# A change to a kernel

A Trainium2 kernel in raw Bass. Each change is traced through the code before it is run; then its result is given, and at the end why.

## The inputs

From the reference program:

~~~python
D_MODEL = 1024
BATCH = 1
SEQ = 1024
DEPTH = 1
ML_H = 4
ML_HD = D_MODEL // 8
ML_W = ML_H * ML_HD
ML_CONV = 4
ML_CHUNK = 64
ATT_H = 8
ATT_KV = 2
ATT_HD = 64
ATT_W = ATT_H * ATT_HD
WINDOW = 128
ATT_BLOCK = WINDOW
ROPE_THETA = 10000.0
MIX_W = ML_W + ATT_W
IN_COLS = 4 * ML_W + 2 * ML_H + ATT_W + 2 * ATT_KV * ATT_HD
D_FF = 2816
FFN_CONV = 3
N_MOD = 6
RMS_EPS = 1e-6
HEAD_DIM = 64
N_Q_HEADS = 8
N_KV_HEADS = 2
Q_PER_KV = N_Q_HEADS // N_KV_HEADS
ATTN_WIDTH = N_Q_HEADS * HEAD_DIM
KV_WIDTH = N_KV_HEADS * HEAD_DIM
ROPE_PAIRS = HEAD_DIM // 4
Q_BLOCK = 128
POOL_WINDOWS = (2, 4, 8, 16)
N_POOL_GROUPS = len(POOL_WINDOWS)
POOL_WIDTH = D_MODEL - ATTN_WIDTH
POOL_GROUP_DIM = POOL_WIDTH // N_POOL_GROUPS
MIX_WIDTH = ATTN_WIDTH + POOL_WIDTH
IN_WIDTH = ATTN_WIDTH + 2 * KV_WIDTH + POOL_WIDTH
D_FF_2 = ((8 * D_MODEL // 3 + 255) // 256) * 256
GRID_W = 64
EPS = 1e-6
_drawn_inputs = setup_inputs
def setup_inputs(seed=0):
    out = dict(first_inputs(seed))
    for name, value in second_inputs(seed + 1).items():
        if name != "x":
            out[name + "_2"] = value
    return out
def setup_inputs(seed=0):
    import zlib
    import numpy as np
    out = dict(_drawn_inputs(seed))
    spreads = {}
    factors = {'pre_mix_g': 3.751,
     'ml_conv_b': 8.0,
     'ml_i_b': 200.0,
     'ml_norm_g': 7.46,
     'attn_sinks': 8.0,
     'attn_norm_g': 4.042,
     'post_mix_g': 3.787,
     'pre_ffn_g': 2.773,
     'ffn_conv_b': 6.994,
     'post_ffn_g': 3.962,
     'norm1_g_2': 2.774,
     'q_norm_g_2': 8.0,
     'k_norm_g_2': 8.0,
     'pool_b_2': 6.442,
     'pool_scale_2': 3.127,
     'norm2_g_2': 7.709}
    for name, (base, spread) in spreads.items():
        noise = np.random.default_rng([zlib.crc32(name.encode()), seed]).standard_normal(out[name].shape)
        drawn = base * np.exp(spread * noise) if base else spread * noise
        out[name] = __import__('jax').numpy.asarray(drawn.astype(out[name].dtype))
    for name, factor in factors.items():
        out[name] = (out[name] * factor).astype(out[name].dtype)
    return out
~~~

## The kernel

This version passes the check below. Parts that the changes do not touch are left out, as marked.

~~~python
import math
from contextlib import ExitStack
import concourse.bass as bass
from concourse import mybir
F32 = mybir.dt.float32
F32R = mybir.dt.float32r
ALU = mybir.AluOpType
ACT = mybir.ActivationFunctionType
AX = mybir.AxisListType
P = 128
D = 1024
T = 1024
DK = D // P
NB = T // P
HALF = 512
FF = 2816
FT = FF // P
ML_H = 4
ML_W = ML_H * P
GATE_COL = 4 * ML_W
EPS = 1e-6
NEG = -1e30
SC = 0.125
RING = 4
RAW = 2
# ... lines 26 to 29 left out
T_FF = T_OUT + DK
T_IN2 = T_FF + 4
# ... lines 32 to 48 left out
    def __init__(self, off, i=None, per=0):
        self.off, self.i, self.per = off, i, per
# ... lines 51 to 54 left out
    def half(self, mul=1, add=0):
        return At(self.off // 2, self.i, self.per // 2).val(mul, add)
# ... lines 57 to 66 left out
class Chain:
    def __init__(self, eng, sem, start):
        self.eng, self.sem, self.n, self.box = eng, sem, start[0], start
    def step(self, ins):
        ins.then_inc(self.sem, 1)
        self.n += 1
        self.box[0] = self.n
    def wait(self, back=0):
        if self.n - back > 0:
            self.eng.wait_ge(self.sem, self.n - back)
    def link(self, ins):
        self.step(ins)
        self.wait()
def block_kernel(nc, a, out):
    ctx = ExitStack()
    with ctx:
        def sb(name, shape, dt=F32):
            return ctx.enter_context(nc.sbuf_tensor(name, shape, dt))
        sems, cleared = {}, []
        def sem(name):
            if name not in sems:
                sems[name] = cleared.pop() if cleared else ctx.enter_context(nc.semaphore(name))
            return sems[name]
# ... lines 90 to 97 left out
        par = sb("par", [P, 384])
        mod = sb("mod", [P, 48])
        coef = sb("coef", [P, 48])
# ... lines 101 to 107 stand in the diff
        with nc.sbuf_tensor("selF", [P, ML_H, P], F32) as select_rows, nc.sbuf_tensor("bandR", [P, 2, 2 * P], F32R) as bandR, \
             nc.sbuf_tensor("gateR", [P, 2, DK, 64], F32R) as gateR, nc.sbuf_tensor("gateF", [P, DK, 64], F32) as gateF:
            pass
        selF = select_rows[0:ML_H, :, :]
        shared = sb("shared", [P, 2560])
        raw = sb("raw", [P, RAW, D])
        with nc.sbuf_tensor("row_hi", [P, RING * D], F32) as row_hi:
            pass
        whi = sb("whi", [P, RING, D], F32R)
        with nc.sbuf_tensor("row_lo", [P, RING * D], F32) as row_lo:
            pass
        wlo = sb("wlo", [P, RING, D], F32R)
# ... lines 120 to 125 left out
        cbuf = sb("cbuf", [P, 4, T])
# ... lines 127 to 147 left out
        x_park = nc.dram_tensor("x_park", (P, DK, T), F32, kind="Internal").ap()
        spill = nc.dram_tensor("spill", (P, 6, T), F32, kind="Internal").ap()
        q_parts = nc.dram_tensor("query_parts", (P, NB, 4, 2, P), F32, kind="Internal").ap()
        loaded = [sem("weights_loaded0"), sem("weights_loaded1")]
        hi_done, lo_done = sem("weights_hi"), sem("weights_lo")
# ... lines 153 to 157 left out
        def load(sp, w, src):
            sp.wait_ge(hi_done, w.val(add=1))
            sp.wait_ge(lo_done, w.val(add=1))
            dst = raw[:, w.off % RAW, :]
# ... lines 162 to 175 stand in the diff
            if part == 0:
                act.wait_ge(gate, n)
            else:
                act.wait_ge(used, w.val(add=1))
            nc.scalar.activation(whi[:, w.off % RING, cols_], raw[:, w.off % RAW, cols_], ACT.Copy)\
              .then_inc(done if part == 0 else hi_done, 1)
        def split_lo_half(dve, w, part, ready, n, done):
            cols_ = slice(part * HALF, (part + 1) * HALF)
            if part == 0:
                dve.wait_ge(ready, n)
            else:
                dve.wait_ge(hi_done, w.val(add=1 + RAW))
            nc.vector.tensor_tensor(wlo[:, w.off % RING, cols_], raw[:, w.off % RAW, cols_],
                                    whi[:, w.off % RING, cols_].bitcast(F32), ALU.subtract)\
              .then_inc(done if part == 0 else lo_done, 1)
        def multiplied(eng, w):
            eng.wait_ge(used, w.val(add=1 + RING))
# ... lines 193 to 213 left out
        def product(pe, acc, w):
            s = w.off % RING
            pe.wait_ge(lo_done, w.val(add=1 + RAW))
# ... lines 217 to 225 left out
        def half(h):
            return slice(h * HALF, (h + 1) * HALF)
        def product_by_tiles(pe, acc, w, between, passed=None):
            s = w.off % RING
            pe.wait_ge(lo_done, w.val(add=1 + RAW))
# ... lines 231 to 289 left out
        par_in = ar(68, 3, P)
        band = gateF[:, :, :].rearrange("p a b -> p (a b)").rearrange("p (b k) -> p b k", b=2)
        csil, sinks, qg, kg = small[:, 0:8], small[:, 8:16], small[:, 16:17], small[:, 17:18]
        qg_scaled = coef[:, 36:37]
        gbias, eps, sinks_in, csig = small[:, 18:19], small[:, 19:20], small[:, 24:32], small[:, 32:40]
        s_par, s_small, s_c = sem("params_loaded"), sem("small_loaded"), sem("c_loaded")
# ... lines 296 to 321 left out
        class Norm:
# ... lines 323 to 338 left out
            def act_rstd(self, act, r):
                nc.scalar.activation(self.rstd[r], self.sums[r], ACT.Ln, bias=eps, scale=1.0 / D).then_inc(self.log_done, 1)
                act.wait_ge(self.log_done, r + 1)
                nc.scalar.activation(self.rstd[r], self.rstd[r], ACT.Exp, scale=-0.5).then_inc(self.rstd_done, 1)
            def act(self, act):
# ... lines 344 to 353 left out
                for k in range(DK):
                    act.wait_ge(self.scaled, last * DK + k + 1)
                    if self.shift is None:
                        ins = nc.scalar.activation(hhi[:, k, :], cbuf[:, k % 2, :], ACT.Copy)
                    else:
                        ins = nc.scalar.activation(hhi[:, k, :], cbuf[:, k % 2, :], ACT.Identity, bias=self.shift(k))
                    ins.then_inc(self.op_hi, 1)
                if self.park:
                    act.wait_ge(self.parked, 16)
            def pe(self, pe):
                if self.rounds == 2:
                    for k in range(DK):
                        pe.wait_ge(self.sq_done, k + 1)
                        sum_squares(self.sums[1], cbuf[:, k % 2, :], k == 0, k == DK - 1).then_inc(self.sum_done, 1)
            def pe_pair(self, pe, w, u0):
                pair_products(pe, w, self.op_lo, u0)
            def dve(self, dve):
                src, y, last = self.src, self.y, self.rounds - 1
# ... lines 372 to 385 left out
                for k in range(DK + 1):
# ... lines 387 to 392 left out
                    if k >= 1:
                        j = k - 1
                        dve.wait_ge(self.op_hi, j + 1)
                        if self.shift is None:
                            ins = nc.vector.tensor_tensor(hlo[:, j, :], cbuf[:, j % 2, :],
                                                          hhi[:, j, :].bitcast(F32), ALU.subtract)
                        else:
                            ins = nc.vector.scalar_tensor_tensor(
                                out=hlo[:, j, :], in0=cbuf[:, j % 2, :], scalar=self.shift(j),
                                in1=hhi[:, j, :].bitcast(F32), op0=ALU.add, op1=ALU.subtract)
                        ins.then_inc(self.op_lo, 1)
                if self.park:
                    dve.wait_ge(self.parked, 16)
        norm_mix = Norm("norm_mix", xt, lambda k: coef_col(0, k), lambda k: mod[:, k:k + 1], given=x_sums)
        with nc.Block("setup") as block:
# ... lines 408 to 414 stand in the diff
                def select(view, pattern, base, mult, fill=1.0, op=ALU.not_equal):
                    ch.link(nc.gpsimd.affine_select(out=view, in_=view, compare_op=op, fill=fill, base=base,
                                                    pattern=pattern, channel_multiplier=mult))
                select(identF[:, :], [[-1, P]], 0, 1)
                select(causal[:, :], [[1, P]], 0, -1, fill=NEG, op=ALU.is_ge)
# ... lines 420 to 429 stand in the diff
                ch.link(nc.gpsimd.memset(band[:, 0, 0:P], NEG))
                nc.gpsimd.memset(small[:, 20:21], 0.0).then_inc(consts, 1)
            @block.sync
            def _(sp):
# ... lines 434 to 441 left out
                    if n >= len(ada_slots):
                        sp.wait_ge(ada_added, n - len(ada_slots) + 1)
                    ada_load(n)
# ... lines 445 to 454 stand in the diff
                for g in range(2):
                    src = a["w_in"][0].rearrange("(k p) c -> p k c", p=P)[:, :, GATE_COL + 4 * g:GATE_COL + 4 * g + 4]
                    sp.dma_start(gateF[:, :, 32 * g:32 * g + 4], src).then_inc(gate_loaded, 16)
                for w in range(RAW, 4):
                    load(sp, At(w), tile_source(At(w)))
            @block.tensor
            def _(pe):
                pe.sem_inc(used, RING)
                pe.wait_ge(s_pool, 10)
                pe.wait_ge(s_c, 16)
                nc.tensor.transpose(c_turned, c_in, identF[0:DK, 0:DK]).then_inc(c_done, 1)
# ... lines 466 to 470 left out
                def turn(k):
                    if k >= 2:
                        pe.wait_ge(x_copied, k - 1)
                    for b in range(NB):
                        if k == 0 and b % 4 == 0:
                            pe.wait_ge(s_x[b // 4], 16)
                        mm = nc.tensor.transpose(down[k % 2][:, b * P:(b + 1) * P], xin[:, b, k * P:(k + 1) * P],
                                                 identF[:, :])
                    mm.then_inc(x_turned, 1)
# ... lines 480 to 498 left out
            def _(act):
# ... lines 500 to 505 left out
                for name, k in PAR_ROWS:
                    if not name.startswith("pad"):
                        src = srcs[name] if name in srcs else a[name].rearrange("a (j p) -> (a j) p", p=P)
                        act.dma_start(par_in[r % P:r % P + k, r // P, :], src).then_inc(s_par, 16)
                    r += k
                act.sem_inc(hi_done, RAW)
# ... lines 512 to 517 left out
                nc.scalar.activation(identR[:, :], identF[:, :], ACT.Copy).then_inc(consts, 1)
                nc.scalar.activation(bandR[:, :, :], band, ACT.Copy).then_inc(consts, 1)
# ... lines 520 to 529 left out
            def _(dve):
                dve.sem_inc(lo_done, RAW)
                dve.wait_ge(c_sig, 1)
                ch = Chain(dve, s_dve, dve_n)
# ... lines 534 to 536 left out
                for n in range(ADA_FIRST * DK):
# ... lines 538 to 545 left out
                    if n == 12:
                        dve.wait_ge(par_copied, 1)
                        dve.wait_ge(ada_reduced, 1)
                        ch.link(modulate(0, up[1][:, 0:DK]))
                for w in range(AHEAD):
                    split_lo(dve, At(w))
                dve.wait_ge(ada_reduced, 2)
                ch.link(modulate(1, up[1][:, HALF:HALF + DK]))
# ... lines 554 to 562 stand in the diff
                self.scaled_y, self.keep, self.back_parts = scaled_y, keep, back_parts
                self.shifted = sem(name + "_shifted") if keep is not None and shift is not None else None
                self.src, self.gain, self.shift, self.full = src, gain, shift, full
                self.y, self.y_gain, self.x_in, self.x_back = y, y_gain, x_in, x_back
                self.rounds = 2 if y is not None else 1
# ... lines 568 to 584 left out
            def count(self, r, k, h, first):
# ... lines 586 to 589 left out
                at = max(full, first)
# ... lines 591 to 599 left out
            def square(self, act, r, k, h, src):
# ... lines 601 to 605 left out
                nc.scalar.activation(cbuf[:, self.slot(r, k), tok], src[:, tok], ACT.Square).then_inc(self.squared[r], 1)
# ... lines 607 to 609 left out
            def add_squares(self, pool, r, h, ks):
                for k in ks:
# ... lines 612 to 616 left out
                    nc.gpsimd.tensor_tensor(total, total, cbuf[:, self.slot(r, k), tok], ALU.add).then_inc(self.added[r], 1)
            def pe_sums(self, pe, r, h):
                first = self.n_total(r)
                pe.wait_ge(self.added[r], self.n_added(r, first - 1, h))
# ... lines 621 to 652 left out
            def dve_operands(self, dve, h, ks):
                tok, n0 = half(h), h * DK
                for k in ks:
# ... lines 656 to 663 left out
                    if k >= 1:
                        j = k - 1
                        dve.wait_ge(self.op_hi, n0 + j + 1)
                        if self.shift is None or self.shifted:
                            ins = nc.vector.tensor_tensor(hlo[:, j, tok], self.operand(j, tok),
# ... lines 669 to 674 left out
            def act_operands(self, act, h, ks):
                tok = half(h)
                for k in ks:
# ... lines 678 to 682 left out
                    if self.shift is None or self.shifted:
                        ins = nc.scalar.activation(hhi[:, k, tok], self.operand(k, tok), ACT.Copy)
                    else:
                        ins = nc.scalar.activation(hhi[:, k, tok], self.operand(k, tok), ACT.Identity, bias=self.shift(k))
# ... lines 687 to 746 left out
        tables_in, raw_copied, rotated, rope_step = (sem("rope1_" + x) for x in ("tables", "copied", "rotated", "steps"))
        query_hi, query_lo = sem("query_hi"), sem("query_lo")
        hi_stored = [sem("query_hi_stored0"), sem("query_hi_stored1")]
        query_hi_of = [ar(16, T).bitcast(F32R), ar(20, T).bitcast(F32R)]
        def store_query(dma, j, lo, part, sem_):
            for b in range(2):
                dma.dma_start(q_parts[64 * lo:64 * lo + 64, :, j, b, :],
                              part[64 * b:64 * b + 64, :].rearrange("p (n t) -> p n t", t=P)).then_inc(sem_, 16)
# ... lines 755 to 773 left out
        def tok(c):
            return slice(c * P, (c + 1) * P)
        def exponents(dve, c):
            dve.wait_ge(rows_in[c // 2], 16)
            nc.vector.tensor_tensor(row_bc[:, :, tok(c)], row_bc[:, :, tok(c)],
                                    causal[:, :].unsqueeze(1).to_broadcast([P, ML_H, P]), ALU.add).then_inc(masked, 1)
        def exponentials(act, c):
            act.wait_ge(masked, c + 1)
# ... lines 782 to 787 stand in the diff
            sp.dma_start(sin_1, a["rope"][:, 1, :]).then_inc(tables_in, 16)
            for t in range(4, N_IN + 4):
                load(sp, At(t), tile_source(At(t)))
                for n in late_at(t - 2):
# ... lines 792 to 795 left out
                        sp.wait_ge(gains_stored, 16)
                        sp.wait_ge(g_pe, 1)
                    if n >= LATE:
# ... lines 799 to 804 stand in the diff
                    for c in range(0, NB, 2):
                        two = slice(c * P, (c + 2) * P)
                        sp.dma_start(row_bc[:, :, two], rows_dram[:, two].partition_broadcast(P))\
# ... lines 808 to 811 left out
        def in_pe(pe):
            norm_mix.pe_pair(pe, 0, 0)
            pe.wait_ge(gate_hi, 2)
            for hf in range(2):
                tok = slice(hf * HALF, (hf + 1) * HALF)
# ... lines 817 to 821 left out
            for t in range(2, N_IN):
                pe.wait_ge(up_free, t + 1)
                product(pe, up[t % 2], At(t))
                if t == 6:
                    pe.wait_ge(g_act, 5)
                    for i, row in enumerate((row_i, row_z, row_w, row_m)):
                        for c in range(NB):
                            at = (i * NB + c) * ML_H
# ... lines 830 to 840 left out
        def in_act(act):
            def rotate(r):
                if r:
                    act.wait_ge(rope_step, 3 * r)
                for quarter in (0, 32, 64, 96):
                    src, dst = slice(quarter, quarter + 32), slice(quarter ^ 32, (quarter ^ 32) + 32)
                    nc.scalar.activation(turned_sin[dst, :], cbuf[src, ROPED[r] % 4, :], ACT.Copy,
                                         scale=-1.0 if quarter & 32 else 1.0).then_inc(rotated, 1)
# ... lines 849 to 853 left out
            for t in range(N_IN):
                if t >= 2:
                    split_hi(act, At(t + AHEAD))
                if 4 <= t < 8:
# ... lines 858 to 862 left out
                    nc.scalar.activation(query_hi_of[n % 2], cbuf[:, (t - 2) % 4, :], ACT.Copy).then_inc(query_hi, 1)
# ... lines 864 to 872 left out
                c, acc, kind = cbuf[:, t % 4, :], up[t % 2][:, :], kind_of(t)
# ... lines 874 to 919 left out
            def link(ins):
                ins.then_inc(g_dve, 1)
                n[0] += 1
                dve.wait_ge(g_dve, n[0])
# ... lines 924 to 1168 left out
            def turn(c):
                if c:
                    pe.wait_ge(c_tokens, c)
                    pe.wait_ge(c_weights, c)
                for h in range(ML_H):
                    if c == 0:
                        pe.wait_ge(up_free, N_IN - 1 + h)
                    nc.tensor.transpose(ps_k[:, h, :], qk[:, 4 + h, tok(c)], identF[:, :])
                    nc.tensor.transpose(ps_v[:, h, :], vt[:, h, tok(c)], identF[:, :])
                    mm = nc.tensor.matmul(ps_s[:, h, :], qk[:, 4 + h, tok(c)], qk[:, h, tok(c)], start=True, stop=True)
                mm.then_inc(c_turned, 1)
# ... lines 1180 to 1305 left out
        cos_t, sin_t = ar(40, T), ar(44, T)
        gflat = gateR[:, :, :, :].rearrange("p i a b -> p (i a b)")
        hflat, lflat = hhi[:, :, :].rearrange("p k t -> p (k t)"), hlo[:, :, :].rearrange("p k t -> p (k t)")
        def attention(name, full, stage, ka, va, mix=None, following=None):
# ... lines 1310 to 1373 left out
                def pe(self, pe):
                    for c in range(NB):
                        mm = nc.tensor.transpose(down[0][:, c * P:(c + 1) * P], va[:, c * P:(c + 1) * P], identF[:, :])
                    mm.then_inc(S["vturned"], 1)
# ... lines 1378 to 1430 left out
            with nc.Block(name) as block:
# ... lines 1432 to 1556 left out
                def _(pe):
# ... lines 1558 to 1586 left out
                    def turn(n, e):
                        u, sl = unit(n, e), e % 2
                        pe.wait_ge(S["scaled"], u.val(add=1))
                        for h in range(2):
                            ge(pe, S["p_lo"], At(2 * u.off + h, u.i, 2 * u.per), -1)
                            for k in range(4):
                                src = prob[sl][:, (4 * h + k) * P:(4 * h + k + 1) * P] if full else \
                                    prob[sl][:, k * wk + h * P:k * wk + (h + 1) * P]
                                mm = nc.tensor.transpose(ps_t[:, (4 * h + k) * P:(4 * h + k + 1) * P], src,
                                                         identF[:, :])
                            mm.then_inc(S["turned"], 1)
# ... lines 1598 to 1632 left out
                    def body(n, more):
                        for e in range(per_n):
# ... lines 1635 to 1649 left out
                            if group_under(n, e) is not None:
                                if full:
                                    part = e % units
# ... lines 1653 to 1664 left out
                def _(dve):
# ... lines 1666 to 1700 left out
                    def outputs(n, gr, g):
                        dve.wait_ge(S["out_copy"], gr.val(add=1))
                        for half in range(2):
                            o_ = ps_o[side(gr)][0:64, :].rearrange("p (j s t) -> p j s t", s=2, t=P)[:, :, half, :]
                            t_ = otmp[0:64, :].rearrange("p (j s t) -> p j s t", s=2, t=P)[:, :, half, :]
                            ins = nc.vector.tensor_tensor(qa[64 * half:64 * half + 64, 2 * g:2 * g + 2, tokens(n)],
                                                          o_, t_, ALU.add)
                        ins.then_inc(S["out"], 1)
# ... lines 1709 to 1722 left out
                    def body(n, more):
                        for e in range(per_n):
# ... lines 1725 to 1737 left out
                            if gr is not None and full:
# ... lines 1739 to 1741 left out
                            outputs(n, group(n, per_n - 1), 1)
                    query_blocks(dve, ahead, body)
                    if full:
# ... lines 1745 to 1751 stand in the diff
                self.keys = keys
            def sp(self, sp, first_query):
                in_sp(sp)
                chunk_sp(sp, first_query)
            def act(self, act):
                in_act(act)
                chunk_act(act, self.keys)
                self.keys.act_values(act)
# ... lines 1760 to 1766 left out
            def pe(self, pe):
                in_pe(pe)
                self.last_turn = chunk_pe(pe, self.keys)
                pe.wait_ge(c_scaled, NB)
# ... lines 1771 to 1778 left out
        class Mix:
# ... lines 1780 to 1844 left out
            def act(self, act):
                def hi(h, j):
# ... lines 1847 to 1894 left out
            def pe(self, pe):
                norm, base = self.norm, self.base
                self.lead.pe_pair(pe, base, self.u0)
                for t in (2, 3):
                    pe.wait_ge(up_free, self.u0 + t + 1)
                    product(pe, up[t % 2], At(base + t))
                for i in range(4):
                    if i < 2:
                        pe.wait_ge(up_free, self.u0 + 4 + i + 1)
                    pe.wait_ge(lo_done, base + 4 + i + 1 + RAW)
                    product_half(quad[i], base + 4 + i, 0).then_inc(self.first_half, 1)
                product_half(quad[0], base + 4, 1, range(0, 4))
                norm.pe_sums(pe, 0, 0)
                product_half(quad[0], base + 4, 1, range(4, DK)).then_inc(used, 1)
                for i in (1, 2):
                    product_half(quad[i], base + 4 + i, 1).then_inc(used, 1)
                product_half(quad[3], base + 7, 1, range(0, 5))
                if norm.rounds == 2:
                    norm.pe_sums(pe, 1, 0)
                product_half(quad[3], base + 7, 1, range(5, DK)).then_inc(used, 1)
# ... lines 1915 to 1990 left out
        class SplitFeedForward:
# ... lines 1992 to 1994 left out
            T_AT = {1: (0, 0), 3: (0, 1), 2: (4, 1), 4: (4, 0)}
            T_OF = {1: 2, 2: 3, 4: 1, 5: 4}
            T_SPLITS = [(i, k) for k in range(4) for i in (1, 3, 2)] + [(4, k) for k in range(4)]
            DOWN = (("11", None, None, 0), ("12", None, None, 1), ("22", None, None, 6), ("sum", None, None, 4),
# ... lines 1999 to 2001 left out
            X_PARTS = ((0, 1), (4, 1), (4, 0), (0, 0))
# ... lines 2003 to 2258 left out
            def pe(self, pe):
                F = self.F
                self.lead.pe(pe)
                self.norm.pe_quad(pe, self.base)
                for j in range(2, self.PAIRS):
                    self.pe_pair(pe, j)
                self.pe_units(pe)
# ... lines 2266 to 2371 left out
                nc.vector.tensor_tensor(self.wl(e), self.weight(j, e), self.wh(e).bitcast(F32), ALU.subtract).then_inc(F["wlo"], 1)
# ... lines 2373 to 2381 left out
                nc.vector.tensor_tensor(self.hid[p], acc, g, ALU.mult).then_inc(self.F["first"], 1)
# ... lines 2383 to 2406 left out
                nc.vector.tensor_tensor(self.wl(e), self.sums[s], self.wh(e).bitcast(F32), ALU.subtract).then_inc(F["lo"], 1)
# ... lines 2408 to 2825 left out
                nc.vector.tensor_tensor(self.hid[p], v, g, ALU.mult).then_inc(self.F["first"], 1)
# ... lines 2827 to 3011 left out
        class Pooling:
# ... lines 3013 to 3019 left out
            def link(self, pool, ins):
                ins.then_inc(self.step, 1)
                self.steps += 1
                pool.wait_ge(self.step, self.steps)
# ... lines 3024 to 3028 left out
            def sums(self, pool, g, n):
                one, two = padded[4], padded[g]
                pool.wait_ge(self.given, n)
# ... lines 3032 to 3052 left out
            def last_mean(self, pool):
                u, s = pool_u[:, 0, :], cbuf[:, 3, :]
                pool.wait_ge(self.given, 4)
# ... lines 3056 to 3077 left out
            def act(self, act, g):
                act.wait_ge(self.product_done, self.order(g))
                nc.scalar.activation(pool_u[:, g, :], self.bank(g)[:, :], ACT.Identity, bias=coef[:, 32 + g:33 + g],
                                     scale=par_col("pool_scale_2", g)).then_inc(self.biased, 1)
        pooling = Pooling()
        ROPED2 = (0, 5, 6, 7, 8)
        POOLED2 = (2, 3, 4, 9)
        q_stored = [sem(f"query_stored{j}") for j in range(4)]
        tables, squared, summed, logs, roots, normed, turned, stepped, q_hi, q_lo, passed = (
            sem("rope2_" + x) for x in ("tables", "squares", "sums", "logs", "rstd", "normed", "rotated", "steps",
                                        "hi", "lo", "passed"))
# ... lines 3089 to 3094 stand in the diff
            def row_of(self, t):
                return kvq[:, t + 4 if t < 2 else t - 5, :]
            def hi_part(self, j):
                return cbuf[:, 1 if j < 3 else 3, :]
# ... lines 3099 to 3134 stand in the diff
                for t in range(4, N_IN2):
                    pe.wait_ge(up_free, in2_base + t + 1)
                    w, acc = At(t + T_IN2), up[t % 2]
                    if t < 6:
# ... lines 3139 to 3153 stand in the diff
                pe.wait_ge(stepped, 15)
                pooling.product(pe, 1)
            def pe_unit(self, pe, e):
# ... lines 3157 to 3159 left out
                    pooling.product(pe, 3)
            def root(self, act, n):
                act.wait_ge(summed, n + 1)
# ... lines 3163 to 3173 stand in the diff
                act.wait_ge(norm1_2.parked, 32)
                for t in range(N_IN2):
                    if t >= 2:
# ... lines 3177 to 3182 stand in the diff
                        act.wait_ge(passed, 2)
                        self.keys.act_keys(act, 0)
                    if t >= 6:
# ... lines 3186 to 3191 stand in the diff
                    if t in POOLED2:
                        g = (t - 1) % 8 % 4
                        if g:
                            nc.scalar.activation(padded[g][:, 8:8 + T], acc, ACT.Copy)
                        else:
                            act.wait_ge(passed, 6)
                            self.keys.act_values(act)
                            multiplied(act, At(t + T_IN2))
                        nc.scalar.activation(pool_u[:, g, :], acc, ACT.Copy).then_inc(up_free, 1)
                        act.wait_ge(up_free, in2_base + t + 3)
                        act.sem_inc(pooling.given, 1)
                    else:
                        nc.scalar.activation(self.row_of(t), acc, ACT.Copy).then_inc(up_free, 1)
                    if t in ROPED2:
                        n = ROPED2.index(t)
                        act.wait_ge(up_free, in2_base + t + 3)
                        nc.scalar.activation(cbuf[:, 2 + n % 2, :], self.row_of(t), ACT.Square).then_inc(squared, 1)
                self.query_hi(act, 3)
            def act_unit(self, act, e):
# ... lines 3211 to 3221 stand in the diff
                nc.vector.scalar_tensor_tensor(out=row, in0=row, scalar=kg if n == 0 else qg_scaled, in1=head_root,
# ... lines 3223 to 3230 stand in the diff
                dve.wait_ge(stepped, 3 * n + 2)
                nc.vector.tensor_tensor(row, row, turned_sin2, ALU.add).then_inc(stepped, 1)
            def query_lo(self, dve, j):
                row = self.row_of(5 + j)
                dve.wait_ge(q_hi, j + 1)
                nc.vector.tensor_tensor(row.bitcast(F32R), row, self.hi_part(j), ALU.subtract).then_inc(q_lo, 1)
            def dve(self, dve):
                ffn1.dve(dve)
# ... lines 3239 to 3244 stand in the diff
                        self.rope(dve, 0)
                    if t >= 7:
                        self.query_lo(dve, t - 7)
                    if t >= 6:
                        self.head_norm(dve, t - 5)
                    if 6 <= t < 9:
                        self.rope(dve, t - 5)
                dve.wait_ge(passed, 4)
                self.keys.dve_keys(dve, 0)
                self.keys.dve_keys(dve, 1)
                self.rope(dve, 4)
            def dve_second(self, dve):
                self.keys.dve_values(dve)
# ... lines 3258 to 3260 left out
            def pool(self, pool):
# ... lines 3262 to 3270 left out
                pool.wait_ge(pooling.mean, 3)
                pool.wait_ge(passed, 4)
                for s in retired_later:
# ... lines 3274 to 3280 stand in the diff
                self.op_hi, self.op_lo, self.lows = sem("mix2_hi"), sem("mix2_lo"), DK
                self.order = (6, 7, 0, 1, 5, 2, 3, 4)
            def tile(self, j):
                return qa[:, j, :] if j < 4 else pool_u[:, j - 4, :]
            def hi(self, act, j):
# ... lines 3286 to 3300 left out
            def pe_pair(self, pe, w, u0):
                pe.wait_ge(sem("attn2_exp"), 8 * NB)
                for t in range(2):
                    pe.wait_ge(up_free, u0 + t + 1)
                    pe.wait_ge(lo_done, w + t + 1 + RAW)
# ... lines 3306 to 3439 left out
            def turn(self, o, k, b):
                return nc.tensor.transpose(o, xt[:, k, b * P:(b + 1) * P], identF[:, :])
            def pe(self, pe, i):
                b = self.EARLY[i]
                if i >= 2:
                    pe.wait_ge(self.copied, i - 1)
                for k in range(DK):
                    mm = self.turn(up[b % 2][:, k * P:(k + 1) * P], k, b)
                mm.then_inc(self.turned, 1)
# ... lines 3449 to 3497 left out
_INS = ["x", "c", "w_ada", "b_ada", "pre_mix_g", "w_in", "ml_conv_w", "ml_conv_b", "ml_i_b", "ml_f_b", "ml_norm_g",
# ... lines 3499 to 3509 left out
    row = ((t // 64).astype(f)[None, :] * inv[:, None]).astype(f)
    col = ((t % 64).astype(f)[None, :] * inv[:, None]).astype(f)
    two = _np.tile(_np.concatenate([row, row, col, col]), (2, 1))
    rope = _np.stack([_np.cos(one), _np.sin(one), _np.cos(two), _np.sin(two)], axis=1).astype(f)
# ... lines 3514 to 3524 left out
    rope, edge = position_tables()
    given = {**{n: _np.ascontiguousarray(inputs[n]) for n in _INS}, "rope": rope, "edge": edge}
# ... lines 3527 to 3533 left out
~~~

## The check

Each version is built for the chip and then run in the instruction-level simulator with its race detector on. The run must end, and the outputs must be finite and agree with the reference within bounds. A version can fail by a data race, a semaphore race, a deadlock, NaN or inf, wrong values, a read of memory that it has not written, or a refusal by the build. The simulator fills memory that was never written with NaN and refuses most reads of bytes that still belong to an earlier tile.

## Change 1, to the kernel above

~~~diff
--- before.py
+++ after.py
@@ -101,7 +101,7 @@
         identF = sb("identF", [P, P])
         onesF = sb("onesF", [P, P])
         pairF = sb("pairF", [P, P])
-        rotB = sb("rotB", [P, P])
+        pairQ = sb("pairQ", [P, P])
         causal = sb("causal", [P, P])
         small = sb("small", [P, 64])
         identR = sb("identR", [P, P], F32R)
@@ -162,14 +162,42 @@
             if len(src.shape) == 3:
                 dst = dst.rearrange("p (k c) -> p k c", k=DK)
             sp.dma_start(dst, src).then_inc(loaded[w.off % RAW], 16)
+        HEADS2 = {0: "key", 5: "query", 6: "query", 7: "query", 8: "query"}
+        def head_kind(w):
+            return HEADS2.get(w.off - T_IN2) if w.i is None else None
+        def loaded_order(v, b):
+            return v.rearrange("p (n b j) -> p n b j", b=2, j=16)[:, :, b, :]
+        def head_order(v, kind, b):
+            if kind == "key":
+                return v.rearrange("p (n b a j) -> p n b a j", b=2, a=2, j=16)[:, :, b, :, :]\
+                        .rearrange("p n a j -> p n (a j)")
+            return v.rearrange("p (k b m) -> p k b m", b=2, m=64)[:, :, b, :]
+        def head_parts(hi, lo, src, kind, b):
+            n = dict(a=2) if kind == "key" else dict(a=4)
+            view = "p (n a) j -> p n a j"
+            given = loaded_order(src, b).rearrange(view, **n)
+            return [head_order(v, kind, b).rearrange("p n (a j) -> p n a j", j=16) for v in (hi, lo)] + [given]
         def split_hi(act, w):
             act.wait_ge(loaded[w.off % RAW], w.half(16, 16))
             act.wait_ge(used, w.val(add=1))
-            nc.scalar.activation(whi[:, w.off % RING, :], raw[:, w.off % RAW, :], ACT.Copy).then_inc(hi_done, 1)
+            hi, lo, src = whi[:, w.off % RING, :], wlo[:, w.off % RING, :], raw[:, w.off % RAW, :]
+            if head_kind(w):
+                for b in range(2):
+                    hi_b, _, src_b = head_parts(hi, lo, src, head_kind(w), b)
+                    ins = nc.scalar.activation(hi_b, src_b, ACT.Copy)
+                ins.then_inc(hi_done, 1)
+            else:
+                nc.scalar.activation(hi, src, ACT.Copy).then_inc(hi_done, 1)
         def split_lo(dve, w):
             dve.wait_ge(hi_done, w.val(add=1 + RAW))
-            nc.vector.tensor_tensor(wlo[:, w.off % RING, :], raw[:, w.off % RAW, :],
-                                    whi[:, w.off % RING, :].bitcast(F32), ALU.subtract).then_inc(lo_done, 1)
+            hi, lo, src = whi[:, w.off % RING, :], wlo[:, w.off % RING, :], raw[:, w.off % RAW, :]
+            if head_kind(w):
+                for b in range(2):
+                    hi_b, lo_b, src_b = head_parts(hi, lo, src, head_kind(w), b)
+                    ins = nc.vector.tensor_tensor(lo_b, src_b, hi_b.bitcast(F32), ALU.subtract)
+                ins.then_inc(lo_done, 1)
+            else:
+                nc.vector.tensor_tensor(lo, src, hi.bitcast(F32), ALU.subtract).then_inc(lo_done, 1)
         def split_hi_half(act, w, part, gate, n, done):
             cols_ = slice(part * HALF, (part + 1) * HALF)
             act.wait_ge(loaded[w.off % RAW], w.half(16, 16))
@@ -408,7 +436,7 @@
             @block.gpsimd
             def _(pool):
                 ch = Chain(pool, s_pool, pool_n)
-                for m in (par_in, identF, onesF, pairF, rotB, causal, selF, band):
+                for m in (par_in, identF, onesF, pairF, pairQ, causal, selF, band):
                     ch.step(nc.gpsimd.memset(m[tuple([slice(None)] * len(m.shape))], 1.0 if m is onesF else 0.0))
                 ch.step(nc.gpsimd.memset(eps, EPS))
                 ch.wait()
@@ -420,10 +448,9 @@
                 select(selF[:, :, :], [[-1, ML_H], [0, P]], 0, 1)
                 for b in range(2):
                     ch.link(nc.gpsimd.memset(pairF[64 * b:64 * b + 64, 64 * b:64 * b + 64], 1.0))
-                for m, h in ((rotB, 16),):
-                    v = m[:, :].rearrange("k (g s j) -> k g s j", s=2, j=h)
-                    select(v[:, :, 0, :], [[-2 * h, P // (2 * h)], [-1, h]], -h, 1, fill=-1.0)
-                    select(v[:, :, 1, :], [[-2 * h, P // (2 * h)], [-1, h]], 0, 1)
+                for b in range(4):
+                    rows_ = pairQ[32 * b:32 * b + 32, :].rearrange("p (s h x) -> p s h x", s=2, h=2)
+                    ch.link(nc.gpsimd.memset(rows_[:, :, b % 2, :], 1.0))
                 for b in range(2):
                     select(band[:, b, :], [[-1, 2 * P]], P, 1, fill=NEG, op=ALU.is_ge)
                     select(band[:, b, :], [[1, 2 * P]], -1, -1, fill=NEG, op=ALU.is_ge)
@@ -445,10 +472,6 @@
                 for w in range(RAW):
                     load(sp, At(w), tile_source(At(w)))
                 sp.dma_start(sinks_in, a["attn_sinks"].partition_broadcast(P)[:, 0, :]).then_inc(s_small, 16)
-                for b in range(2):
-                    for col, name in ((16, "q_norm_g_2"), (17, "k_norm_g_2")):
-                        sp.dma_start(small[64 * b:64 * b + 64, col:col + 1], a[name].rearrange("a p -> p a"))\
-                          .then_inc(s_small, 16)
                 sp.dma_start(small[0:4, 18:19], a["ml_i_b"].rearrange("a p -> p a")).then_inc(s_small, 16)
                 sp.dma_start(small[32:36, 18:19], a["ml_f_b"].rearrange("a p -> p a")).then_inc(s_small, 16)
                 sp.wait_ge(gate_zero, 1)
@@ -554,9 +577,8 @@
                 ch.step(gains(0, "pre_mix_g", 1))
                 ch.step(nc.vector.tensor_tensor(coef[:, 32:36], par_col("pool_b_2", 0, 4), par_col("pool_scale_2", 0, 4),
                                                 ALU.mult))
-                dve.wait_ge(s_small, 16 * 7)
+                dve.wait_ge(s_small, 16 * 3)
                 nc.vector.tensor_scalar(sinks, sinks_in, -1.0, None, ALU.mult).then_inc(sinks_scaled, 1)
-                nc.vector.tensor_scalar(qg_scaled, qg, SC, None, ALU.mult)
         class HalfNorm:
             def __init__(self, name, src, gain, shift, full, y=None, y_gain=None, x_in=None, x_back=None,
                          scaled_y=None, keep=None, back_parts=1):
@@ -782,6 +804,20 @@
             for h in range(ML_H):
                 ins = nc.scalar.activation(row_bc[:, h, tok(c)], row_bc[:, h, tok(c)], ACT.Exp, bias=cols[:, 0, c, h:h + 1])
             ins.then_inc(decayed, 1)
+        heads_staged = sem("rope2_staged")
+        tables_2 = nc.dram_tensor("rope2_tables", (P, 2, T), F32, kind="Internal").ap()
+        head_gains = nc.dram_tensor("head_gains", (2, P), F32, kind="Internal").ap()
+        def stage_heads(sp):
+            for block_ in range(4):
+                for ax in range(2):
+                    rows_ = slice(32 * block_ + 16 * ax, 32 * block_ + 16 * ax + 16)
+                    sp.dma_start(tables_2[rows_, :, :], a["rope"][32 * ax:32 * ax + 16, 2:4, :]).then_inc(heads_staged, 16)
+            for h in range(2):
+                src = [a[n][0].rearrange("(a b j) -> b a j", a=2, b=2) for n in ("q_norm_g_2", "k_norm_g_2")]
+                dst = (head_gains[0].rearrange("(b h a j) -> h b a j", b=2, h=2, a=2)[h],
+                       head_gains[1].rearrange("(h b a j) -> h b a j", b=2, h=2, a=2)[h])
+                for d, s in zip(dst, src):
+                    sp.dma_start(d, s).then_inc(heads_staged, 16)
         def in_sp(sp):
             norm_mix.sp(sp)
             sp.dma_start(cos_1, a["rope"][:, 0, :]).then_inc(tables_in, 16)
@@ -799,6 +835,8 @@
                         sp.wait_ge(late_added, n - LATE + 1)
                     sp.dma_start(late_row[n % LATE], ada_rows(ADA_FIRST + n // DK, n % DK))\
                       .then_inc(late_loaded[n % LATE], 16)
+                if t == 8:
+                    stage_heads(sp)
                 if t == N_IN - 1:
                     sp.wait_ge(rows_stored, 16)
                     sp.wait_ge(late_reduced, 6 - ADA_FIRST)
@@ -1745,7 +1783,7 @@
                         following.dve(dve)
         lasting = ("weights_loaded0", "weights_loaded1", "weights_hi", "weights_lo", "tiles_multiplied", "up_free",
                    "dve_step", "spilled0", "spilled1", "spilled2", "spilled3", "gate_rows_stored", "gain_rows_stored",
-                   "query_hi_stored0", "query_hi_stored1")
+                   "query_hi_stored0", "query_hi_stored1", "rope2_staged")
         used_up = [n for n in sems if n not in lasting]
         class FirstLead:
             def __init__(self, keys):
@@ -3089,6 +3127,7 @@
         in2_base = n_up[0]
         n_up[0] += N_IN2
         head_root, turned_sin2 = down[0][:, :], down[1][:, :]
+        gain_ready = sem("rope2_query_weights")
         class SecondInput:
             def __init__(self, keys):
                 self.keys = keys
@@ -3099,36 +3138,38 @@
             def sp(self, sp):
                 ffn1.sp(sp)
                 pooling.sp(sp)
-                sp.dma_start(cos_t, a["rope"][:, 2, :]).then_inc(tables, 16)
-                sp.dma_start(sin_t, a["rope"][:, 3, :]).then_inc(tables, 16)
+                sp.wait_ge(heads_staged, 16 * 12)
+                sp.dma_start(cos_t, tables_2[:, 0, :]).then_inc(tables, 16)
+                sp.dma_start(sin_t, tables_2[:, 1, :]).then_inc(tables, 16)
+                for i in range(2):
+                    sp.dma_start(small[:, 16 + i:17 + i], head_gains[i:i + 1, :].rearrange("a p -> p a")).then_inc(tables, 16)
                 for t in range(4, N_IN2 + 4):
                     load(sp, At(t + T_IN2), tile_source(At(t + T_IN2)))
                     if t >= 11:
                         self.store(sp, t - 11)
             def store(self, sp, j):
                 sp.wait_ge(q_hi, j + 1)
-                store_query(sp, j, 0, self.hi_part(j), q_stored[j])
+                self.store_part(sp, j, 0, self.hi_part(j))
                 sp.wait_ge(q_lo, j + 1)
-                store_query(sp, j, 1, self.row_of(5 + j), q_stored[j])
+                self.store_part(sp, j, 1, self.row_of(5 + j))
+            def store_part(self, sp, j, lo, part):
+                for b in range(2):
+                    for h in range(2):
+                        at, src = 64 * lo + 32 * b, 64 * b + 32 * h
+                        sp.dma_start(q_parts[at:at + 32, :, j, h, :],
+                                     part[src:src + 32, :].rearrange("p (n t) -> p n t", t=P)).then_inc(q_stored[j], 16)
             def sp_query(self, sp, j):
                 if j == 3:
                     self.store(sp, j)
-                sp.wait_ge(q_stored[j], 64)
+                sp.wait_ge(q_stored[j], 128)
             def head_sums(self, pe, n):
                 pe.wait_ge(squared, n + 1)
                 if n:
                     pe.wait_ge(normed, n)
                 for h in range(2):
-                    mm = nc.tensor.matmul(head_root[:, half(h)], pairF[:, :], cbuf[:, 2 + n % 2, half(h)], start=True, stop=True)
+                    mm = nc.tensor.matmul(head_root[:, half(h)], (pairQ if n else pairF)[:, :], cbuf[:, 2 + n % 2, half(h)],
+                                          start=True, stop=True)
                 mm.then_inc(summed, 1)
-            def rotate(self, pe, n):
-                pe.wait_ge(normed, n + 1)
-                if n:
-                    pe.wait_ge(stepped, 3 * n)
-                for h in range(2):
-                    mm = nc.tensor.matmul(turned_sin2[:, half(h)], rotB[:, :], self.row_of(ROPED2[n])[:, half(h)], start=True,
-                                          stop=True)
-                mm.then_inc(turned, 1)
             def pe(self, pe):
                 ffn1.pe(pe)
                 norm1_2.pe_quad(pe, T_IN2)
@@ -3139,15 +3180,18 @@
                         product(pe, acc, w)
                         if t == 4:
                             self.head_sums(pe, 0)
-                        else:
-                            self.rotate(pe, 0)
                     else:
                         n = t - 5
-                        between = {2: lambda n=n: self.head_sums(pe, n), 6: lambda n=n: self.rotate(pe, n)}
+                        between = {2: lambda n=n: self.head_sums(pe, n)}
                         if t == 9:
-                            between[7] = lambda: self.keys.pe(pe)
+                            between[7] = self.values_turned(pe)
                         product_by_tiles(pe, acc, w, between, passed if t == 9 else None)
                 pe.wait_ge(up_free, in2_base + 8 + 3)
+            def values_turned(self, pe):
+                def turn():
+                    pe.wait_ge(normed, 5)
+                    self.keys.pe(pe)
+                return turn
             def pe_second(self, pe):
                 pe.wait_ge(up_free, in2_base + 9 + 3)
             def pe_third(self, pe):
@@ -3163,11 +3207,22 @@
                 nc.scalar.activation(head_root, head_root, ACT.Ln, bias=eps, scale=1.0 / 64).then_inc(logs, 1)
                 act.wait_ge(logs, n + 1)
                 nc.scalar.activation(head_root, head_root, ACT.Exp, scale=-0.5).then_inc(roots, 1)
+            def rotate(self, act, n):
+                row = self.row_of(ROPED2[n])
+                act.wait_ge(normed, n + 1)
+                if n:
+                    act.wait_ge(stepped, 3 * n)
+                w = 64 if n else 32
+                for at in range(0, P, 2 * w):
+                    first, second = slice(at, at + w), slice(at + w, at + 2 * w)
+                    nc.scalar.activation(turned_sin2[first, :], row[second, :], ACT.Copy, scale=-1.0)
+                    ins = nc.scalar.activation(turned_sin2[second, :], row[first, :], ACT.Copy)
+                ins.then_inc(turned, 1)
             def query_hi(self, act, j):
                 act.wait_ge(stepped, 3 * j + 6)
                 if 0 < j < 3:
                     act.wait_ge(q_lo, j)
-                    act.wait_ge(q_stored[j - 1], 64)
+                    act.wait_ge(q_stored[j - 1], 128)
                 nc.scalar.activation(self.hi_part(j).bitcast(F32R), self.row_of(5 + j), ACT.Copy).then_inc(q_hi, 1)
             def act(self, act):
                 ffn1.act(act)
@@ -3177,6 +3232,7 @@
                         split_hi(act, At(t + T_IN2 + AHEAD))
                     if t == 5:
                         self.root(act, 0)
+                        self.rotate(act, 0)
                     if t >= 7:
                         self.query_hi(act, t - 7)
                     if t == 9:
@@ -3186,6 +3242,8 @@
                         self.root(act, t - 5)
                     if t == 9:
                         self.keys.act_keys(act, 1)
+                    if t >= 6:
+                        self.rotate(act, t - 5)
                     if t < N_IN2 - 1:
                         multiplied(act, At(t + T_IN2))
                     acc = (quad[t] if t < 4 else up[t % 2])[:, :]
@@ -3211,11 +3269,11 @@
                 if e == 0:
                     pooling.act(act, 1)
                     act.wait_ge(q_lo, 3)
-                    act.wait_ge(q_stored[2], 64)
+                    act.wait_ge(q_stored[2], 128)
                 if e in (2, 3):
                     pooling.act(act, e)
                 if e == 4:
-                    act.wait_ge(q_stored[3], 64)
+                    act.wait_ge(q_stored[3], 128)
             def head_norm(self, dve, n):
                 row = self.row_of(ROPED2[n])
                 dve.wait_ge(roots, n + 1)
@@ -3223,8 +3281,6 @@
                                                op0=ALU.mult, op1=ALU.mult).then_inc(normed, 1)
             def rope(self, dve, n):
                 row = self.row_of(ROPED2[n])
-                if n == 0:
-                    dve.wait_ge(tables, 32)
                 dve.wait_ge(turned, n + 1)
                 nc.vector.tensor_tensor(turned_sin2, turned_sin2, sin_t, ALU.mult).then_inc(stepped, 1)
                 nc.vector.tensor_tensor(row, row, cos_t, ALU.mult).then_inc(stepped, 1)
@@ -3239,6 +3295,10 @@
                 for t in range(N_IN2):
                     if t >= 2:
                         split_lo(dve, At(t + T_IN2 + AHEAD))
+                    if t == 4:
+                        dve.wait_ge(tables, 64)
+                        nc.vector.tensor_scalar(qg_scaled, qg, SC, None, ALU.mult).then_inc(gain_ready, 1)
+                        dve.wait_ge(gain_ready, 1)
                     if t == 5:
                         self.head_norm(dve, 0)
                     if t == 6:
@@ -3274,7 +3334,7 @@
                     pool.sem_clear(s)
                 self.keys.pool_zeros(pool)
             def pool_last(self, pool):
-                pool.wait_ge(q_stored[3], 64)
+                pool.wait_ge(q_stored[3], 128)
                 pooling.last_mean(pool)
         class Operands:
             def __init__(self):
~~~

### Trace

1. Hunks in order.
- 101: SBUF `rotB` becomes `pairQ`, same [P, P].
- 162: `split_hi`/`split_lo` permute columns for tiles T_IN2+0, 5..8 in `whi`/`wlo`.
- 408, 420: memsets build `pairQ`; the `rotB` selects go.
- 445, 554: four gain DMAs leave `s_small`; its wait goes from 7 to 3 transfers; `qg_scaled` leaves setup.
- 782, 799: DRAM `tables_2` and `head_gains`, semaphore `heads_staged`, and `stage_heads` at t == 8.
- 1745: "rope2_staged" becomes lasting.
- 3089, 3099: `gain_ready`; tables and gains loaded on `tables`; `store_part`; q_stored counts 128; PE `rotate` removed.
- 3139: `values_turned` waits on `normed`.
- 3163 to 3186: ACT `rotate` writes `down[1]`.
- 3211, 3274: waits of 128. 3223, 3239: the `tables` wait moves to t == 4.

2. Column permutation. The loaded column order is (k h a b j), since the tables are `concatenate([row, row, col, col])`, 16 each. `loaded_order` gives [P, 32, 16] with stride 32, n = (k,h,a). For key, the destination "p (n b a j)" has n = 16; slicing b gives [P,16,2,16]; source n = (k,h), a = 2 gives the same shape. Element (k,h,a,b,j) goes to 128k+64h+32b+16a+j. For query, "p (k b m)" gives [P,8,64], then [P,8,4,16]; the column becomes 128k+64b+32h+16a+j. Both are bijections over 1024 columns. At most three free dimensions are used, which the Trainium skill's DVE scalar-operand page gives as the `s3s3d3_tt` form.

3. Is one increment on the last of two splits enough? ACT and DVE queues are strict FIFO as the Trainium skill states in its TensorE page. Each pair is issued on one engine, both halves are disjoint, and `hi_done` or `lo_done` sits on the second engine instruction. The consumer `split_lo` waits `w.val(add=1 + RAW)`, so it starts after the second. Counts stay one per tile.

4. Does tile T_IN2+0 go through the permuting function? In `SecondInput` the splits at t = 2.. take `At(t + T_IN2 + AHEAD)`, which cannot be tile 0. Its split is in omitted lines; if `split_hi_half` handled it, the key would stay unpermuted. The printed lines show no such use. This stays as a residual risk. Keys of HEADS2 match `ROPED2 = (0, 5, 6, 7, 8)`.

5. Tables. `tables_2[32*block_+16*ax : +16]` takes `rope[32*ax : +16, 2:4]`. Key partition 64h+32b+16a+j is block 2h+b, axis a; query partition 64b+32h+16a+j is block 2b+h, axis a. Both get the angle of (a, j), and b does not alter cos or sin. All eight 16-row strips are written, so nothing is read unwritten. Gains: source (b a j) strides 16, 32, 1; q destination strides 64, 16, 1 at offset 32h; k destination strides 32, 16, 1 at offset 64h. Both rows of 128 are filled.

6. Staging order. `stage_heads` issues 8 + 4 = 12 DMAs, 192 increments. The reader waits `16 * 12` before issuing, which is the full-count wait required by the Trainium skill's DMA page. The count keeps its meaning because "rope2_staged" is lasting. The trigger t == 8 occurs once in `range(4, N_IN + 4)`, as `in_pe` reaches t == 6 and the code has `if t == N_IN - 1`.

7. `s_small`. Remaining increments: sinks, `ml_i_b`, `ml_f_b`, 48 = 16*3. Columns 16 and 17 are now filled by two later DMAs; with cos and sin that is four transfers, and DVE waits `tables, 64` at t == 4. `qg_scaled` is then written and `dve.wait_ge(gain_ready, 1)` covers the same-engine read. First readers are `head_norm(0)` at t == 5 (kg) and `head_norm(1)` at t == 6. The earlier wait cannot block SP: the four DMAs precede its load loop. It also covers the removed wait in `rope(0)`.

8. `pairQ`. Rows 32b.. get ones where the column's h equals b % 2, so rows 0-31 sum with columns 0-31 and 64-95. Query partitions 64b+32h share h exactly there. Key (n = 0) keeps `pairF`, blocks of 64. The initial zero memset includes pairQ and `ch.wait()` precedes the ones; each is linked.

9. ACT `rotate`. For n = 0, w = 32: at = 0 and 64, giving first = -second, second = first. For queries w = 64, at = 0 only. Starts are 0, 32, 64, 96, output fp32 PSUM from ACT, legal. The old select put -1 at source s = 1 for output s = 0: same sign. `turned` rises once, on the last copy, so DVE may rewrite `row` only after all reads.

10. Does ACT writing `down[1]` collide? `rotate(n)` waits `stepped, 3 * n`, so rope n-1's product and final read ended. For n = 0, any quad result living in `down[1]` was drained by ACT's own copy at t ≤ 3. If quads use it, t = 3 is POOLED2 and waits its own `up_free`. Later users already had to follow rope(4)'s steps (`pe.wait_ge(stepped, 15)`), and stepped implies turned.

11. Circular waits, first trip t = 5: PE head_sums(0) ran at t = 4; ACT root(0); DVE head_norm(0); ACT rotate(0). ACT's split_hi of t = 5 comes before, so DVE's split_lo is served. t = 6: DVE rope(0) needs turned 1, already given; ACT root(1) needs summed 2 from PE tile 6, whose `squared` 2 came at ACT t = 5; head_norm(1), rotate(1) with stepped 3, rope(1).

12. Middle, t = 8: query_hi(1) needs stepped 9 (rope(2), DVE t = 7), q_lo 1 (DVE t = 7) and q_stored[0] 128. SP reaches store(0) after load 11, which needs splits through tile 9 if AHEAD is 2, done at ACT t = 7. No cycle.

13. Last, t = 9: PE between 2 runs head_sums(4) after normed 4; ACT root(4); DVE head_norm(4) gives normed 5; PE `values_turned` waits 5 before transposing into `down[0]`. This wait replaces the one lost with PE rotate(4) and protects `head_root`, which head_norm(4) reads. ACT rotate(4) needs normed 5 and stepped 12, both before DVE's dve_keys. rope(4) follows on turned 5. `between[7]` receives the returned callable.

14. Query stores. q_parts row 64lo+32b+(a,j) at head h takes part 64b+32h+(a,j), matching the key's in-head order b,a,j, so scores are unchanged. Each part is 4 DMAs, 64; hi and lo make 128. The printed waits (query_hi, act_unit twice, sp_query, pool_last) all say 128.

15. Names. A semaphore and a DRAM tensor are both called "rope2_tables"; the printed lines do not show whether that matters, and `sem` may take a cleared object instead. The extra semaphores are two; the total cannot be formed.

16. Weighing: no printed line gives a fault. The riskiest access is the transpose into `down[0]` after PE's rotation left, closed by `pe.wait_ge(normed, 5)`; ACT's write into `down[1]` is closed by `act.wait_ge(stepped, 3 * n)`. What remains is the unseen split of tile 0, which would give wrong values. The forecast is a pass.

Verdict before the run: it passes the check (chance of passing: 80 in 100).

### Result

The version passed the check. It also gave the right result on a Trainium2 chip.

## Why change 1 passed

A near version failed with a data race:

~~~text
PsumBankConflict: PSUM bank conflict (core 0): PE WRITE(ps2) and the earlier Activation WRITE(ps2) both use PSUM bank 4, partitions 0-31, and nothing orders them: the earlier instruction is Activation instruction #1082 and engine PE is only synchronized with Activation instructions through #1077.
Prior Instruction I-8795 : ACT Activation wait:S[ada_loaded2]>=5 out=[dt.float32@ps2_set:[[1024, 128], [1, 1024]]] in=[dt.float32@ps2_set:[[1024, 128], [1, 1024]], dt.float32@small_set+19:[[64, 128], [1, 1]], 0.015625, 0] func=ActivationFunctionType.Ln  update:S[ada_loaded1]++1
[cut]
~~~

From that version to this one:

~~~diff
--- before.py
+++ after.py
@@ -3185,7 +3185,12 @@
                         between = {2: lambda n=n: self.head_sums(pe, n)}
                         if t == 9:
-                            between[7] = lambda: self.keys.pe(pe)
+                            between[7] = self.values_turned(pe)
                         product_by_tiles(pe, acc, w, between, passed if t == 9 else None)
                 pe.wait_ge(up_free, in2_base + 8 + 3)
+            def values_turned(self, pe):
+                def turn():
+                    pe.wait_ge(normed, 5)
+                    self.keys.pe(pe)
+                return turn
             def pe_second(self, pe):
                 pe.wait_ge(up_free, in2_base + 9 + 3)
~~~

The weak place is the hand-over of `down[0]`, which holds `head_root`, from the last head norm to the value transposes in `self.keys.pe(pe)` at t == 9. The removed PE `rotate` ran for n = 4 at `between` key 6 and began with `pe.wait_ge(normed, n + 1)`, that is 5. With it gone, the last `normed` wait before key 7 is the one in `head_sums(4)`, for 4, which precedes `root(4)`.

The near version called `self.keys.pe(pe)` there directly. Its message names a PE write and an Activation Ln on ps2, bank 4. That Ln has scale 0.015625 = 1/64 and waits for 5, which matches `act.wait_ge(summed, n + 1)` for n = 4. PE was synchronized only through #1077, while the Ln is #1082. The PE instruction is not printed; it is likely the first value transpose.

In this version `pe.wait_ge(normed, 5)` stands first in `turn`. The fifth `normed` comes from `head_norm(4)`, after `roots` reached 5, so the Ln, the Exp and the DVE read have all completed. The message and the code decide the case: both accesses share a bank and nothing orders them. The Trainium skill's PSUM page likewise asks for a semaphore per bank and quadrant. The near version on a chip is not run.

The trace in hindsight. The forecast was right. Step 13 decided it: it saw that `values_turned` replaces the wait lost with PE `rotate(4)` and protects `head_root`. The pass settles step 4's doubt about the unseen split of tile 0, step 10's about what else uses `down[1]`, and step 15's about the shared name "rope2_tables". Steps 4, 10, 12 and 15 rested partly on left-out lines: the first split, the quad layout, the value of AHEAD and the semaphore total. The message also bears out step 15's remark that `sem` may hand out a cleared object, since the Ln waits on `ada_loaded2`.

To carry over. When an instruction moves from one engine to another, list every wait its old copy made on the old engine, and check that later accesses there to the same PSUM bank still have a wait that covers the last reader and writer.
